# A change to a kernel

A Trainium2 kernel in Tile. Each change is traced through the code before it is run; then its result is given, and at the end why.

## The inputs

From the reference program:

~~~python
D_MODEL = 1024
BATCH = 1
SEQ = 2048
DEPTH = 1
DEC_BATCH = 1
DEC_SEQ = 32
PAST_LEN = 512
CHUNK = 64
N_META = 16
H_ATT = 4
D_QK = 64
D_V = 2 * D_QK
W_ATT = H_ATT * D_V
W_CONV = D_MODEL - W_ATT
CONV_W = 3
N_SPLIT = 8
W_IN = W_ATT * 4 + W_CONV * 4
N_BUCKETS = 32
MAX_DIST = 128
Q_BLOCK = 128
EPS = 1e-6
NEG = -1e30
SCALE = D_QK ** -0.5
kernel_name = "hybrid_diffattn_shortconv_stream_step"
f32 = jnp.float32
_drawn_inputs = setup_inputs
def setup_inputs(seed: int = 0) -> dict:
    key = jax.random.key(seed)
    ks = jax.random.split(key, 17)
    nrm = jax.random.normal
    return {
        "x_prompt": nrm(ks[0], (BATCH, SEQ, D_MODEL), f32),
        "x_sample": nrm(ks[1], (DEC_BATCH, DEC_SEQ, D_MODEL), f32),
        "cache_k": nrm(ks[2], (DEPTH, DEC_BATCH, N_META + PAST_LEN, H_ATT, 2 * D_QK), f32),
        "cache_v": nrm(ks[3], (DEPTH, DEC_BATCH, N_META + PAST_LEN, H_ATT, D_V), f32),
        "state_conv": nrm(ks[4], (DEPTH, DEC_BATCH, CONV_W - 1, W_CONV), f32),
        "meta_tokens": nrm(ks[5], (N_META, D_MODEL), f32),
        "rel_bias": 0.1 * nrm(ks[6], (N_BUCKETS, H_ATT), f32),
        "norm_g": 1.0 + 0.1 * nrm(ks[7], (DEPTH, D_MODEL), f32),
        "w_in": nrm(ks[8], (DEPTH, D_MODEL, W_IN), f32) * D_MODEL ** -0.5,
        "conv_w": nrm(ks[9], (DEPTH, CONV_W, W_CONV), f32) * CONV_W ** -0.5,
        "lambda_q1": 0.1 * nrm(ks[10], (DEPTH, D_QK), f32),
        "lambda_k1": 0.1 * nrm(ks[11], (DEPTH, D_QK), f32),
        "lambda_q2": 0.1 * nrm(ks[12], (DEPTH, D_QK), f32),
        "lambda_k2": 0.1 * nrm(ks[13], (DEPTH, D_QK), f32),
        "subln_g": 1.0 + 0.1 * nrm(ks[14], (DEPTH, D_V), f32),
        "w_out": nrm(ks[15], (DEPTH, W_ATT + W_CONV, D_MODEL), f32) * (W_ATT + W_CONV) ** -0.5,
        "final_g": 1.0 + 0.1 * nrm(ks[16], (D_MODEL,), f32),
    }
def setup_inputs(seed=0):
    import zlib
    import numpy as np
    out = dict(_drawn_inputs(seed))
    spreads = {}
    factors = {'rel_bias': 3.55, 'lambda_q1': 200.0, 'lambda_q2': 64.0, 'lambda_k2': 33.224}
    for name, (base, spread) in spreads.items():
        noise = np.random.default_rng([zlib.crc32(name.encode()), seed]).standard_normal(out[name].shape)
        drawn = base * np.exp(spread * noise) if base else spread * noise
        out[name] = __import__('jax').numpy.asarray(drawn.astype(out[name].dtype))
    for name, factor in factors.items():
        out[name] = (out[name] * factor).astype(out[name].dtype)
    return out
~~~

## The kernel

This version passes the check below.

~~~python
import math
from contextlib import ExitStack
import numpy as np
import concourse.bass as bass
import concourse.tile as tile
from concourse import mybir
from concourse.masks import make_identity
from concourse._compat import with_exitstack
F32 = mybir.dt.float32
F32R = mybir.dt.float32r
AF = mybir.ActivationFunctionType
ALU = mybir.AluOpType
AX = mybir.AxisListType
P = 128
D = 1024
KT = D // P
SEQ = 2048
NS = 32
NM = 16
NX = NS + NM
PAST = 512
H = 4
NK = NM + SEQ
QT = 512
NQ = SEQ // QT
EPS = 1e-6
NEG = -1e30
WIN = 256
LV = WIN + P - 1
NP = (12, 6)
CQ, CK, CV, CZ, CB, CC, CU, CG = range(0, 32, 4)
def rel_bucket(rel):
    n = np.abs(rel)
    nf = np.maximum(n, 1).astype(np.float32)
    large = 8 + (np.log(nf / np.float32(8)) / np.float32(math.log(16.0)) * np.float32(8)).astype(np.int32)
    return np.where(rel > 0, 16, 0) + np.where(n < 8, n, np.minimum(large, 15))
@with_exitstack
def hybrid_step(ctx: ExitStack, tc: tile.TileContext, x, xT, ckT, cv, scT, rel_bias, norm_g, w_in,
                conv_w, lam_in, subln_g, w_out, final_g, ohd,
                y_p, y_s, kT_p, v_p, cT_p, kT_s, v_s, cT_s):
    nc = tc.nc
    pool = lambda name, bufs, **kw: ctx.enter_context(tc.tile_pool(name=name, bufs=bufs, **kw))
    const = pool("const", 1)
    xp = pool("xp", 1)
    wp = pool("wp", 2)
    kv = pool("kv", 1)
    pp = pool("pp", 1)
    gp = pool("gp", 8)
    rp = pool("rp", 4)
    op = pool("op", 3)
    ap = pool("ap", 2)
    sm = pool("sm", 3)
    one = pool("one", 1)
    dram = pool("dram", 1, space=bass.MemoryType.DRAM)
    ps_j = pool("ps_j", 2, space=bass.MemoryType.PSUM)
    ps_s = pool("ps_s", 3, space=bass.MemoryType.PSUM)
    ps_t = pool("ps_t", 2, space=bass.MemoryType.PSUM)
    ps_o = pool("ps_o", 1, space=bass.MemoryType.PSUM)
    V, S, G, T = nc.vector, nc.scalar, nc.gpsimd, nc.tensor
    S.preload_act_table_set("natural_log_exp_and_others")
    f32 = lambda a: a.bitcast(F32) if a.dtype == F32R else a
    dma = lambda out, in_: nc.sync.dma_start(f32(out), f32(in_))
    g_tile = lambda n=564: gp.tile([P, 564], F32, tag="g", name="g")[:, :n]
    o_tile = lambda n=QT: op.tile([P, QT], F32, tag="o", name="o")[:, :n]
    r_tile = lambda n=560: rp.tile([P, 560], F32R, tag="r", name="r")[:, :n]
    ident = const.tile([P, P], F32, name="ident")
    make_identity(nc, ident)
    ones = const.tile([P, P], F32, name="ones")
    V.memset(ones, 1.0)
    ones_r = const.tile([P, P], F32R, name="ones_r")
    V.tensor_copy(ones_r, ones)
    ng = const.tile([P, KT], F32, name="ng")
    dma(ng, norm_g.rearrange("o (k p) -> p (o k)", p=P))
    cw = const.tile([P, 3, 4], F32, name="cw")
    dma(cw, conv_w.rearrange("o j (u p) -> p (o j) u", p=P))
    g2 = const.tile([P, 1], F32, name="g2")
    dma(g2, subln_g.rearrange("o p -> p o"))
    V.tensor_scalar(g2, g2, 0.8, None, op0=ALU.mult)
    hist = const.tile([P, 4, 2], F32, name="hist")
    V.memset(hist, 0.0)
    scs = const.tile([P, 4, 2], F32, name="scs")
    dma(scs, scT.rearrange("(u p) j -> p u j", p=P))
    am = [const.tile([96, 256], F32R, name=f"am{i}", tag=f"am{i}") for i in range(2)]
    ms = [const.tile([96, P], F32R, name=f"ms{i}", tag=f"ms{i}") for i in range(H)]
    for t_ in am + ms:
        V.memset(f32(t_), 0.0)
    xh, xl = {}, {}
    rbs = {}
    def x_stats(p):
        ssq = sm.tile([P, 8], F32, tag="ssq", name="ssq", bufs=1)
        for j in range(8):
            xr = one.tile([P, QT], F32, tag="xt", name="xr", bufs=4)
            r0 = NX + QT * p + P * (j // 2)
            dma(xr, x[r0:r0 + P, 512 * (j % 2):512 * (j % 2) + 512])
            S.activation(xr, xr, AF.Square, accum_out=ssq[:, j:j + 1])
        ssp, var, r, w = (sm.tile([P, 4], F32, tag=f"x{i}", name=f"x{i}", bufs=1) for i in range(4))
        V.tensor_reduce(ssp, ssq.rearrange("p (t i) -> p t i", i=2), op=ALU.add, axis=AX.X)
        rsqrt(r, ssp, var, w, 1.0 / D)
        return r
    def x_rms(p, r):
        rb = one.tile([P, NX + QT], F32, tag="rb", name="rb")
        pb = ps_j.tile([P, 512], F32, tag="pj", name="pb")
        dg = one.tile([P, QT], F32, tag="xt", name="dg", bufs=4)
        with tc.high_priority():
            V.tensor_tensor(by_tile(dg), ident.unsqueeze(1).broadcast_to([P, 4, P]),
                            r.unsqueeze(2).broadcast_to([P, 4, P]), op=ALU.mult)
            T.matmul(pb, lhsT=ones, rhs=dg, start=True, stop=True)
            S.copy(rb[:, :QT], pb)
        rbs[p] = rb
    def x_load(p):
        c0 = 0 if p == 0 else NX + QT * p
        tw = NX + QT if p == 0 else QT
        if p == 0:
            pss = [ps_s.tile([P, 512], F32, tag="s", name="pss")[:, :280] for _ in range(2)]
        for k in range(KT):
            xt = g_tile(tw) if p == 0 else one.tile([P, QT], F32, tag="xt", name="xt", bufs=4)
            dma(xt, xT[P * k:P * (k + 1), c0:c0 + tw])
            xh[k] = xp.tile([P, NX + QT], F32R, tag=f"xh{k}", name=f"xh{k}")
            xl[k] = xp.tile([P, NX + QT], F32R, tag=f"xl{k}", name=f"xl{k}")
            with tc.high_priority():
                S.activation(xh[k][:, :tw], xt, AF.Copy, scale=ng[:, k:k + 1])
                V.scalar_tensor_tensor(xl[k][:, :tw], xt, ng[:, k:k + 1], f32(xh[k][:, :tw]),
                                       op0=ALU.mult, op1=ALU.subtract)
            if p == 0:
                for i in range(2):
                    sq = pp.tile([P, 512], F32, tag="p0", name="sq", bufs=NP[0])[:, :280]
                    xi = xt[:, 280 * i:280 * (i + 1)]
                    (G if k % 2 else V).tensor_tensor(sq, xi, xi, op=ALU.mult)
                    T.matmul(pss[i], lhsT=ones, rhs=sq, start=(k == 0), stop=(k == KT - 1))
        if p == 0:
            rb = one.tile([P, NX + QT], F32, tag="rb", name="rb")
            for i in range(2):
                c = slice(280 * i, 280 * (i + 1))
                var, w = (pp.tile([P, 512], F32, tag="p1", name="xv", bufs=NP[1])[:, :280] for _ in range(2))
                rsqrt(rb[:, c], pss[i], var, w, 1.0 / D)
            rbs[0] = rb
    def rsqrt(r, ssum, var, w, scale):
        V.tensor_scalar(var, ssum, scale, EPS, op0=ALU.mult, op1=ALU.add)
        S.activation(r, var, AF.Ln)
        S.activation(r, r, AF.Exp, scale=-0.5)
        V.tensor_tensor(w, r, r, op=ALU.mult)
        V.tensor_tensor(w, w, var, op=ALU.mult)
        V.tensor_scalar(w, w, -0.5, 1.5, op0=ALU.mult, op1=ALU.add)
        V.tensor_tensor(r, r, w, op=ALU.mult)
    def softplus_neg(out, z):
        V.tensor_scalar(out, z, -1.0, 40.0, op0=ALU.mult, op1=ALU.min)
        S.activation(out, out, AF.Exp)
        S.activation(out, out, AF.Ln, bias=1.0)
        V.scalar_tensor_tensor(out, z, -1.0, out, op0=ALU.mult, op1=ALU.max)
    def proj(col, p, evac):
        wr = wp.tile([P, KT, P], F32, tag="wraw", name="wr")
        dma(wr, w_in[col])
        wh = wp.tile([P, KT, P], F32R, tag="wh", name="wh")
        wl = wp.tile([P, KT, P], F32R, tag="wl", name="wl")
        S.copy(wh, wr)
        (V if p == 0 and col in (CK, CV) else G).tensor_tensor(wl, wr, f32(wh), op=ALU.subtract)
        blks = [(0, 280), (280, 560)] if p == 0 else [(0, QT)]
        for b0, b1 in blks:
            ps = ps_j.tile([P, 512], F32, tag="pj", name="pj")[:, :b1 - b0]
            for k in range(KT):
                for i, (a, b) in enumerate(((wh, xh), (wh, xl), (wl, xh))):
                    T.matmul(ps, lhsT=a[:, k], rhs=b[k][:, b0:b1],
                             start=(k == 0 and i == 0), stop=(k == KT - 1 and i == 2))
            evac(ps, b0, b1)
    ksd = [dram.tile([2, P, NK], F32, name=f"ksd{h}", tag=f"ksd{h}") for h in range(H)]
    vd = [dram.tile([2, P, 16, P], F32, name=f"vd{h}", tag=f"vd{h}") for h in range(H)]
    cat = [dram.tile([P, 4, KT, P], F32, name=f"cat{p}", tag=f"cat{p}") for p in range(NQ)]
    cat_s = dram.tile([P, KT, NS], F32, name="cat_s")
    by_tile = lambda a: a.rearrange("p (t c) -> p t c", c=P)
    sig_l = {}
    def unit_a(h, p):
        tw = NX + QT if p == 0 else QT
        f0 = tw - QT
        k0 = 0 if p == 0 else NM + QT * p
        ks0 = NS if p == 0 else 0
        kn = tw - ks0
        st = {}
        k32, kh, kl = g_tile(tw), r_tile(tw), r_tile(tw)
        def ev_k(ps, b0, b1):
            V.tensor_tensor(k32[:, b0:b1], ps, rbs[p][:, b0:b1], op=ALU.mult)
            S.copy(kh[:, b0:b1], k32[:, b0:b1])
            G.tensor_tensor(kl[:, b0:b1], k32[:, b0:b1], f32(kh[:, b0:b1]), op=ALU.subtract)
        proj(CK + h, p, ev_k)
        dma(kT_p[h, :, k0:k0 + kn], k32[:, ks0:])
        ks = [kv.tile([P, NK], F32R, tag=f"ks{c}", name=f"ks{c}") for c in range(2)]
        for c in range(2):
            for i, src in enumerate((kh, kl)):
                if p > 0:
                    dma(ks[c][64 * i:64 * i + 64, :k0], ksd[h][i, 64 * c:64 * c + 64, :k0])
                dma(ks[c][64 * i:64 * i + 64, k0:k0 + kn], src[64 * c:64 * c + 64, ks0:])
        if p < NQ - 1:
            for i, src in enumerate((kh, kl)):
                dma(ksd[h][i, :, k0:k0 + kn], src[:, ks0:])
        st["ks"] = ks
        if p == 0:
            dma(kT_s[h], k32[:, :NS])
            kts = one.tile([P, PAST + NX], F32, tag="kts", name="kts")
            dma(kts[:, :PAST + NM], ckT[h])
            V.tensor_copy(kts[:, PAST + NM:], k32[:, :NS])
            st["kts"] = kts
        v32t = g_tile(tw)
        def ev_v(ps, b0, b1):
            V.tensor_tensor(v32t[:, b0:b1], ps, rbs[p][:, b0:b1], op=ALU.mult)
        proj(CV + h, p, ev_v)
        vh = kv.tile([P, 16, P], F32R, tag="vh", name="vh")
        vl = kv.tile([P, 16, P], F32R, tag="vl", name="vl")
        if p > 0:
            dma(vh[:, :4 * p], vd[h][0, :, :4 * p])
            dma(vl[:, :4 * p], vd[h][1, :, :4 * p])
        new = slice(4 * p, 4 * p + 4)
        pt = ps_j.tile([P, 512], F32, tag="pj", name="ptv").rearrange("p (j d) -> p j d", d=P)
        for j in range(4):
            T.transpose(pt[:, j], v32t[:, f0 + P * j:f0 + P * (j + 1)], ident)
        v32 = g_tile(512).rearrange("p (j d) -> p j d", d=P)
        S.copy(v32, pt)
        V.tensor_copy(vh[:, new], v32)
        G.tensor_tensor(vl[:, new], v32, f32(vh[:, new]), op=ALU.subtract)
        r0 = NM + QT * p
        dma(v_p[r0:r0 + QT, h].rearrange("(j q) d -> q j d", q=P), v32)
        if p < NQ - 1:
            dma(vd[h][0, :, new], vh[:, new])
            dma(vd[h][1, :, new], vl[:, new])
        if p == 0:
            pe = ps_j.tile([P, 512], F32, tag="pj", name="pte")[:NX, :P]
            T.transpose(pe, v32t[:, :NX], ident)
            ve = one.tile([NX, P], F32, tag="ve", name="ve")
            S.copy(ve, pe)
            dma(v_s[:, h], ve[:NS])
            dma(v_p[:NM, h], ve[NS:NX])
            m = ms[h]
            S.copy(m[32:48], pe[NS:NX])
            S.copy(m[0:16], pe[NS:NX])
            V.tensor_tensor(m[64:80], pe[NS:NX], f32(m[32:48]), op=ALU.subtract)
            cvt = one.tile([P, 5, P], F32, tag="cvt", name="cvt")
            dma(cvt[:, :4], cv[:PAST, h].rearrange("(j q) d -> q j d", q=P))
            dma(cvt[:NM, 4], cv[PAST:PAST + NM, h])
            dma(cvt[NM:NX, 4], ve[:NS])
            st["cvt"] = cvt
        st["v"] = (vh, vl)
        qh, ql, q32 = r_tile(tw), r_tile(tw), g_tile(tw)
        qs = None
        if p == 0:
            qs = one.tile([P, 2 * NS], F32, tag="qs", name="qs")
            G.memset(qs, 0.0)
        def ev_q(ps, b0, b1):
            V.scalar_tensor_tensor(q32[:, b0:b1], ps, 0.125, rbs[p][:, b0:b1], op0=ALU.mult, op1=ALU.mult)
            S.copy(qh[:, b0:b1], q32[:, b0:b1])
            G.tensor_tensor(ql[:, b0:b1], q32[:, b0:b1], f32(qh[:, b0:b1]), op=ALU.subtract)
            if p == 0 and b0 == 0:
                for c in range(2):
                    V.tensor_copy(qs[64 * c:64 * c + 64, NS * c:NS * (c + 1)], q32[64 * c:64 * c + 64, :NS])
        proj(CQ + h, p, ev_q)
        qd = []
        for c in range(2):
            pair = []
            for i, src in enumerate((qh, ql)):
                q2 = one.tile([P, QT], F32R, tag=f"q{c}{i}", name=f"q{c}{i}")
                for half in range(2):
                    dma(q2[64 * half:64 * half + 64], src[64 * c:64 * c + 64, f0:])
                pair.append(q2)
            qd.append(pair)
        st["q"] = qd
        st["qs"] = qs
        z32, l1 = g_tile(tw), g_tile(tw)
        def ev_z(ps, b0, b1):
            V.tensor_tensor(z32[:, b0:b1], ps, rbs[p][:, b0:b1], op=ALU.mult)
            softplus_neg(l1[:, b0:b1], z32[:, b0:b1])
        proj(CZ + h, p, ev_z)
        st["z"] = (z32, l1)
        return st
    def coefs(nm, l, nch, pn, lam=None):
        n = nm.shape[1]
        lam = lam2 if lam is None else lam
        cf = sm.tile([P, 2, 5], F32, tag="cf", name="cf")[:pn, :n, :nch]
        r = sm.tile([P, 2], F32, tag="r2", name="r2")[:pn, :n]
        if nch == 1:
            V.reciprocal(cf, l)
            V.tensor_tensor(cf, cf, lam[:pn].unsqueeze(2), op=ALU.mult)
            return cf
        M = sm.tile([P, 2], F32, tag="M2", name="M2")[:pn, :n]
        V.tensor_reduce(M, nm, op=ALU.min, axis=AX.X)
        V.tensor_tensor(nm, nm, M.unsqueeze(2).broadcast_to([pn, n, nch]), op=ALU.subtract)
        S.activation(nm, nm, AF.Exp, scale=-1.0)
        V.tensor_tensor(l, l, nm, op=ALU.mult)
        V.tensor_reduce(M, l, op=ALU.add, axis=AX.X)
        V.reciprocal(r, M)
        V.tensor_tensor(r, r, lam[:pn], op=ALU.mult)
        V.tensor_tensor(cf, nm, r.unsqueeze(2).broadcast_to([pn, n, nch]), op=ALU.mult)
        return cf
    def softmax_diff(pn, chunks, mm, bias):
        nch = len(chunks)
        nm = sm.tile([P, 2, 5], F32, tag="nm", name="nm")[:pn, :, :nch]
        l = sm.tile([P, 2, 5], F32, tag="l", name="l")[:pn, :, :nch]
        pr = []
        for j, (c0, w) in enumerate(chunks):
            pr.append([pp.tile([P, 512], F32, tag=f"p{c}", name=f"p{c}", bufs=NP[c])[:pn, :w] for c in range(2)])
            for c in range(2):
                s = ps_s.tile([P, 512], F32, tag="s", name="s")[:pn, :w]
                mm(c, s, c0, w)
                if j == nch - 1:
                    bias(s, w)
                V.tensor_reduce(nm[:, c, j:j + 1], s, op=ALU.max, axis=AX.X, negate=True)
                S.activation(pr[j][c], s, AF.Exp, bias=nm[:, c, j:j + 1], accum_out=l[:, c, j:j + 1])
        cf = coefs(nm, l, nch, pn)
        for j, (a0, a1) in enumerate(pr):
            G.tensor_scalar(a0, a0, cf[:, 0, j:j + 1], 1.0, op0=ALU.mult, op1=ALU.mult)
            V.scalar_tensor_tensor(a0, a1, cf[:, 1, j:j + 1], a0, op0=ALU.mult, op1=ALU.add)
        return [a0 for a0, _ in pr]
    def chunks_of(t):
        n = t + 1
        g = -(-(NM + P * n) // 512)
        cuts = [n * j // g for j in range(g + 1)]
        cols = [0] + [NM + P * c for c in cuts[1:]]
        return [(cols[j], cols[j + 1] - cols[j]) for j in range(g)]
    def cols(a, c, w):
        for (c0, cw_), tl in zip(*a):
            if c0 <= c and c + w <= c0 + cw_:
                return tl[:, c - c0:c - c0 + w]
    def post(n, o32, sq, z, l1, dst):
        sqh = op.tile([P, QT], F32R, tag="sqh", name="sqh", bufs=1)[:, :n]
        sql = op.tile([P, QT], F32R, tag="sql", name="sql", bufs=1)[:, :n]
        V.tensor_copy(sqh, sq)
        V.tensor_tensor(sql, sq, f32(sqh), op=ALU.subtract)
        ps = ps_o.tile([P, 512], F32, tag="po", name="pss")[:, :n]
        T.matmul(ps, lhsT=ones_r, rhs=sqh, start=True, stop=False)
        T.matmul(ps, lhsT=ones_r, rhs=sql, start=False, stop=True)
        f = o_tile(n)
        S.activation(f, ps, AF.Ln, scale=1.0 / P, bias=leps[:, 0:1])
        V.scalar_tensor_tensor(f, f, 0.5, l1, op0=ALU.mult, op1=ALU.add)
        S.activation(f, f, AF.Exp, scale=-1.0)
        V.scalar_tensor_tensor(o32, o32, g2[:, 0:1], f, op0=ALU.mult, op1=ALU.mult)
        G.tensor_tensor(o32, o32, z, op=ALU.mult)
        dma(dst, by_tile(o32) if n == QT else o32)
    def attend(h, p, st):
        (q0h, q0l), (q1h, q1l) = st["q"]
        qd = st["q"]
        ks, (vh, vl), (z32, l1) = st["ks"], st["v"], st["z"]
        f0 = NX if p == 0 else 0
        o32, sq = o_tile(), o_tile()
        for b in range(2):
            tl = [4 * p + 2 * b, 4 * p + 2 * b + 1]
            aa = []
            for t in tl:
                qs = slice(P * (t - 4 * p), P * (t - 4 * p + 1))
                def mm(c, ps, col, w):
                    T.matmul(ps, lhsT=qd[c][0][:, qs], rhs=ks[c][:, col:col + w], start=True, stop=False)
                    T.matmul(ps, lhsT=qd[c][1][:, qs], rhs=ks[c][:, col:col + w], start=False, stop=True)
                def bias(s, w):
                    lo = min(WIN, w)
                    V.tensor_tensor(s[:, w - lo:], s[:, w - lo:], bw[h][:, WIN - lo:], op=ALU.add)
                ch = chunks_of(t)
                aa.append((ch, softmax_diff(P, ch, mm, bias)))
            po = ps_o.tile([P, 512], F32, tag="po", name="po")[:, :256]
            npair = tl[0] // 2 + 1
            for j in range(npair):
                pt = ps_t.tile([P, 2, 256], F32, tag="pt", name="pt")
                last = j == npair - 1
                if last:
                    V.memset(pt[:, 1, :P], 0.0)
                for i in range(2):
                    for qi in range(2):
                        if last and i == 1 and qi == 0:
                            continue
                        T.transpose(pt[:, i, P * qi:P * (qi + 1)], cols(aa[qi], NM + P * (2 * j + i), P), ident)
                ah = ap.tile([P, 2, 256], F32R, tag="ah", name="ah")
                al = ap.tile([P, 2, 256], F32R, tag="al", name="al")
                S.copy(ah, pt)
                V.tensor_tensor(al, pt, f32(ah), op=ALU.subtract)
                for i in range(2):
                    kt = 2 * j + i
                    T.matmul(po, lhsT=vh[:, kt], rhs=ah[:, i], start=(kt == 0), stop=False)
                    T.matmul(po, lhsT=vh[:, kt], rhs=al[:, i], start=False, stop=False)
                    T.matmul(po, lhsT=vl[:, kt], rhs=ah[:, i], start=False, stop=False)
            pm = ps_t.tile([P, 2, 256], F32, tag="pt", name="pm")[:NM, 0]
            for qi in range(2):
                T.transpose(pm[:, P * qi:P * (qi + 1)], cols(aa[qi], 0, NM), ident)
            m = am[b]
            S.copy(m[0:16], pm)
            V.tensor_tensor(m[32:48], pm, f32(m[0:16]), op=ALU.subtract)
            S.copy(m[64:80], pm)
            T.matmul(po, lhsT=ms[h], rhs=m, start=False, stop=True)
            S.copy(o32[:, 256 * b:256 * (b + 1)], po)
            S.activation(sq[:, 256 * b:256 * (b + 1)], po, AF.Square)
        post(QT, o32, sq, z32[:, f0:], l1[:, f0:], cat[p][:, :, h])
    def attend_sample(h, st):
        kts, cvt, q2, (z32, l1) = st["kts"], st["cvt"], st["qs"], st["z"]
        n = PAST + NX
        m = 2 * NS
        chunks = [(0, 256), (256, n - 256)]
        bs = o_tile(160)[:m]
        for c in range(2):
            V.tensor_copy(bs[NS * c:NS * (c + 1)], bw[h][:NS, :160])
        nm = sm.tile([P, 1, 5], F32, tag="nms", name="nms", bufs=1)[:m, :, :2]
        l = sm.tile([P, 1, 5], F32, tag="ls", name="ls", bufs=1)[:m, :, :2]
        aa = []
        for j, (c0, w) in enumerate(chunks):
            s = ps_s.tile([P, 512], F32, tag="s", name="s")[:m, :w]
            T.matmul(s, lhsT=q2, rhs=kts[:, c0:c0 + w], start=True, stop=True)
            if j == 1:
                V.tensor_tensor(s[:, w - 160:], s[:, w - 160:], bs, op=ALU.add)
            V.tensor_reduce(nm[:, 0, j:j + 1], s, op=ALU.max, axis=AX.X, negate=True)
            a = pp.tile([P, 512], F32, tag="p0", name="as", bufs=NP[0])[:m, :w]
            S.activation(a, s, AF.Exp, bias=nm[:, 0, j:j + 1], accum_out=l[:, 0, j:j + 1])
            aa.append(a)
        cf = coefs(nm, l, 2, m, lam_s)
        for j, a in enumerate(aa):
            V.tensor_scalar(a, a, cf[:, 0, j:j + 1], None, op0=ALU.mult)
        pt = ps_t.tile([P, 5, m], F32, tag="pt", name="pts")
        aT = one.tile([P, 5, m], F32, tag="aTs", name="aTs")
        for j in range(5):
            kn = P if j < 4 else NX
            T.transpose(pt[:kn, j], cols((chunks, aa), P * j, kn), ident[:m, :m])
        S.copy(aT[:, :4], pt[:, :4])
        S.copy(aT[:NX, 4], pt[:NX, 4])
        po = ps_o.tile([P, 512], F32, tag="po", name="pos")[:, :m]
        for j in range(5):
            kn = P if j < 4 else NX
            T.matmul(po, lhsT=cvt[:kn, j], rhs=aT[:kn, j], start=(j == 0), stop=(j == 4))
        o32, sq = o_tile(m), o_tile(NS)
        S.copy(o32, po)
        o32 = o32[:, :NS], o32[:, NS:]
        V.tensor_tensor(o32[0], o32[0], o32[1], op=ALU.add)
        S.activation(sq, o32[0], AF.Square)
        post(NS, o32[0], sq, z32[:, :NS], l1[:, :NS], cat_s[:, h])
    def unit_c(u, p):
        tw = NX + QT if p == 0 else QT
        bn = tw + 4 if p == 0 else tw + 2
        ch = g_tile(bn)
        hp = NS + 2 if p == 0 else 0
        V.tensor_copy(ch[:, hp:hp + 2], hist[:, u])
        if p == 0:
            V.tensor_copy(ch[:, 0:2], scs[:, u])
        c32 = g_tile(tw)
        def ev_c(ps, b0, b1):
            V.tensor_tensor(c32[:, b0:b1], ps, rbs[p][:, b0:b1], op=ALU.mult)
            G.tensor_tensor(c32[:, b0:b1], c32[:, b0:b1], rbs[p][:, b0:b1], op=ALU.mult)
        proj(CC + u, p, ev_c)
        def spans(b0, b1):
            if p > 0:
                return [(b0, b1, 2)]
            return ([(b0, NS, 2), (NS, b1, 4)] if b0 == 0 else [(b0, b1, 4)])
        def ev_u(ps, b0, b1):
            for s0, s1, off in spans(b0, b1):
                V.tensor_tensor(ch[:, s0 + off:s1 + off], ps[:, s0 - b0:s1 - b0], c32[:, s0:s1], op=ALU.mult)
        proj(CU + u, p, ev_u)
        V.tensor_copy(hist[:, u], ch[:, bn - 2:])
        if p == 0:
            dma(cT_s[P * u:P * (u + 1)], ch[:, NS:NS + 2])
        if p == NQ - 1:
            dma(cT_p[P * u:P * (u + 1)], ch[:, bn - 2:])
        yc = g_tile(bn - 2)
        V.tensor_scalar(yc, ch[:, :bn - 2], cw[:, 0, u:u + 1], None, op0=ALU.mult)
        V.scalar_tensor_tensor(yc, ch[:, 1:bn - 1], cw[:, 1, u:u + 1], yc, op0=ALU.mult, op1=ALU.add)
        V.scalar_tensor_tensor(yc, ch[:, 2:], cw[:, 2, u:u + 1], yc, op0=ALU.mult, op1=ALU.add)
        t4 = g_tile(tw)
        for s0, s1, off in (spans(0, tw)):
            G.tensor_tensor(yc[:, s0 + off - 2:s1 + off - 2], yc[:, s0 + off - 2:s1 + off - 2], rbs[p][:, s0:s1],
                            op=ALU.mult)
        def ev_b(ps, b0, b1):
            for s0, s1, off in spans(b0, b1):
                V.tensor_tensor(t4[:, s0:s1], ps[:, s0 - b0:s1 - b0], yc[:, s0 + off - 2:s1 + off - 2], op=ALU.mult)
        proj(CB + u, p, ev_b)
        e, zc = g_tile(tw), g_tile(tw)
        def ev_g(ps, b0, b1):
            eb = e[:, b0:b1]
            V.tensor_tensor(zc[:, b0:b1], ps, rbs[p][:, b0:b1], op=ALU.mult)
            softplus_neg(eb, zc[:, b0:b1])
            S.activation(eb, eb, AF.Exp, scale=-1.0)
            G.tensor_tensor(zc[:, b0:b1], zc[:, b0:b1], t4[:, b0:b1], op=ALU.mult)
        proj(CG + u, p, ev_g)
        V.tensor_tensor(t4, zc, e, op=ALU.mult)
        dma(cat[p][:, :, 4 + u], by_tile(t4[:, tw - QT:]))
        if p == 0:
            dma(cat_s[:, 4 + u], t4[:, :NS])
    bw = []
    lam2 = const.tile([P, 2], F32, name="lam2")
    leps = const.tile([P, 1], F32, name="leps")
    lam_s = const.tile([2 * NS, 1], F32, name="lam_s")
    def prep_small():
        rbt = const.tile([32, H], F32, name="rbt")
        dma(rbt, rel_bias)
        oh = g_tile(LV)[:32]
        dma(oh, ohd)
        for h in range(H):
            pv = ps_j.tile([P, 512], F32, tag="pj", name="pv")[:, :LV]
            T.matmul(pv, lhsT=rbt[:, h:h + 1].broadcast_to([32, P]), rhs=oh, start=True, stop=True)
            bvec = g_tile(LV)
            S.copy(bvec, pv)
            bd = dram.tile([P, LV + 1], F32, name=f"bd{h}", tag=f"bd{h}")
            dma(bd[:, :LV], bvec)
            w = const.tile([P, WIN], F32, name=f"bw{h}", tag=f"bw{h}")
            src = bd[:, :]
            toep = bass.AP(tensor=src.tensor, offset=src.offset + P - 1, ap=[[LV, P], [1, WIN]])
            dma(w, toep)
            V.tensor_scalar(w[:64, 192:], w[:64, 192:], NEG, None, op0=ALU.add)
            bw.append(w)
        lt = g_tile(256).rearrange("p (a d) -> p a d", d=64)
        dma(lt, lam_in.rearrange("a d -> (a d)").partition_broadcast(P).rearrange("p (a d) -> p a d", d=64))
        V.tensor_tensor(lt[:, 0], lt[:, 0], lt[:, 1], op=ALU.mult)
        V.tensor_tensor(lt[:, 2], lt[:, 2], lt[:, 3], op=ALU.mult)
        ls = const.tile([P, 2], F32, name="ls")
        V.tensor_reduce(ls[:, 0:1], lt[:, 0], op=ALU.add, axis=AX.X)
        V.tensor_reduce(ls[:, 1:2], lt[:, 2], op=ALU.add, axis=AX.X)
        S.activation(ls, ls, AF.Exp)
        sg = const.tile([P, 2], F32, name="sg")
        V.tensor_tensor(lam2[:, 1:2], ls[:, 1:2], ls[:, 0:1], op=ALU.subtract)
        V.tensor_scalar(lam2[:, 1:2], lam2[:, 1:2], -(0.8 - 0.6), None, op0=ALU.add)
        V.memset(lam2[:, 0:1], 1.0)
        V.tensor_scalar(sg[:, 0:1], lam2[:, 1:2], -1.0, 1.0, op0=ALU.mult, op1=ALU.max)
        V.tensor_tensor(sg[:, 0:1], sg[:, 0:1], lam2[:, 1:2], op=ALU.max)
        V.reciprocal(sg[:, 1:2], sg[:, 0:1])
        V.tensor_scalar(lam2, lam2, sg[:, 1:2], None, op0=ALU.mult)
        for c in range(2):
            V.tensor_copy(lam_s[NS * c:NS * (c + 1)], lam2[NS * c:NS * (c + 1), c:c + 1])
        V.tensor_tensor(leps, sg[:, 1:2], sg[:, 1:2], op=ALU.mult)
        V.tensor_scalar(leps, leps, EPS, None, op0=ALU.mult)
    y0 = [dram.tile([P, 512], F32, name=f"y0_{t}", tag=f"y0_{t}") for t in range(17)]
    ssq0 = const.tile([P, 17], F32, name="ssq0")
    def w_half(n):
        if n == 0:
            his = [xp.tile([P, NX + QT], F32R, tag=f"xh{k}", name=f"woh{k}")[:, :512] for k in range(KT)]
            los = [xp.tile([P, NX + QT], F32R, tag=f"xl{k}", name=f"wol{k}")[:, :512] for k in range(KT)]
        else:
            ks = [kv.tile([P, NK], F32R, tag=f"ks{c}", name=f"wo{c}") for c in range(2)]
            his = [ks[k // 4][:, 512 * (k % 4):512 * (k % 4 + 1)] for k in range(KT)]
            los = [r_tile(512) for _ in range(4)]
            los += [one.tile([P, QT], F32R, tag=f"q{c}{i}", name=f"wq{c}{i}") for c in range(2) for i in range(2)]
        for k in range(KT):
            wr = g_tile(512) if n == 1 and k >= 4 else one.tile([P, QT], F32, tag="xt", name="wr", bufs=4)
            dma(wr, w_out[P * k:P * (k + 1), 512 * n:512 * (n + 1)])
            S.copy(his[k], wr)
            V.tensor_tensor(los[k], wr, f32(his[k]), op=ALU.subtract)
        return his, los
    def load_cat(t, rows, spare=False):
        ct = wp.tile([P, KT, P], F32, tag="wraw", name="ct")
        dma(ct[:, :, :rows], cat_s if t == 16 else cat[t // 4][:, t % 4])
        if spare:
            hl = [[pp.tile([P, 4, P], F32R, tag="p0", name="cs", bufs=NP[0]) for _ in range(2)] for _ in range(2)]
            for i, (chh, cll) in enumerate(hl):
                c = ct[:, 4 * i:4 * i + 4, :rows]
                S.copy(chh[:, :, :rows], c)
                V.tensor_tensor(cll[:, :, :rows], c, f32(chh[:, :, :rows]), op=ALU.subtract)
            return [[t_[:, k] for t_ in (hl[0][j], hl[1][j]) for k in range(4)] for j in range(2)]
        chh = wp.tile([P, KT, P], F32R, tag="wh", name="chh")
        S.copy(chh[:, :, :rows], ct[:, :, :rows])
        if t == 16:
            V.tensor_tensor(chh[:, :, rows:2 * rows], ct[:, :, :rows], f32(chh[:, :, :rows]), op=ALU.subtract)
            return [[chh[:, k] for k in range(KT)], None]
        cll = wp.tile([P, KT, P], F32R, tag="wl", name="cll")
        G.tensor_tensor(cll[:, :, :rows], ct[:, :, :rows], f32(chh[:, :, :rows]), op=ALU.subtract)
        return [[a[:, k] for k in range(KT)] for a in (chh, cll)]
    def half_product(y, c, w, rows, ssq):
        chh, cll = c
        ps = ps_j.tile([P, 512], F32, tag="pj", name="po")
        if cll is None:
            for k in range(KT):
                for i in range(2):
                    T.matmul(ps[:2 * rows], lhsT=chh[k][:, :2 * rows], rhs=w[i][k],
                             start=(k == 0 and i == 0), stop=(k == KT - 1 and i == 1))
            lo = g_tile(512)[:rows]
            S.copy(lo, ps[rows:2 * rows])
            V.tensor_tensor(y, lo, y, op=ALU.add)
        ps = ps[:rows]
        for k in range(KT if cll is not None else 0):
            for i, (a, b) in enumerate(((chh, w[0]), (cll, w[0]), (chh, w[1]))):
                T.matmul(ps, lhsT=a[k][:, :rows], rhs=b[k], start=(k == 0 and i == 0), stop=(k == KT - 1 and i == 2))
        V.tensor_tensor(y, ps, y, op=ALU.add)
        S.activation(g_tile(512)[:rows], y, AF.Square, accum_out=ssq)
    def rows_of(t):
        return (NS, 0) if t == 16 else (P, NX + P * t)
    def out_first(ts, w):
        for t in ts:
            rows, x0 = rows_of(t)
            c = load_cat(t, rows)
            y = g_tile(512)[:rows]
            dma(y, x[x0:x0 + rows, :512])
            half_product(y, c, w, rows, ssq0[:rows, t:t + 1])
            dma(y0[t][:rows], y)
    def out_rest(ts, done, w0):
        w1 = w_half(1)
        fg = [pp.tile([P, 512], F32, tag="p1", name="fg", bufs=NP[1]) for _ in range(2)]
        for n in range(2):
            dma(fg[n], final_g[512 * n:512 * (n + 1)].partition_broadcast(P))
        for t in ts:
            rows, x0 = rows_of(t)
            c = load_cat(t, rows, ts.index(t) % 2 == 1)
            y = [pp.tile([P, 512], F32, tag="p0", name="y", bufs=NP[0])[:rows] for _ in range(2)]
            if t in done:
                dma(y[0], y0[t][:rows])
            else:
                dma(y[0], x[x0:x0 + rows, :512])
                half_product(y[0], c, w0, rows, ssq0[:rows, t:t + 1])
            dma(y[1], x[x0:x0 + rows, 512:])
            ss = sm.tile([P, 1], F32, tag="ss", name="ss")[:rows]
            half_product(y[1], c, w1, rows, ss)
            var, rs, w = (sm.tile([P, 1], F32, tag=f"y{i}", name=f"y{i}")[:rows] for i in range(3))
            V.tensor_tensor(ss, ss, ssq0[:rows, t:t + 1], op=ALU.add)
            rsqrt(rs, ss, var, w, 1.0 / D)
            dst = y_s if t == 16 else y_p[P * t:P * (t + 1)]
            for n in range(2):
                V.scalar_tensor_tensor(y[n], y[n], rs, fg[n][:rows], op0=ALU.mult, op1=ALU.mult)
                dma(dst[:, 512 * n:512 * (n + 1)], y[n])
    after = (((0,), (1,), (2, 3), ()), ((0,), (1,), (2,), (3,)))
    x_load(0)
    for p in range(NQ):
        for h in range(H):
            st = unit_a(h, p)
            if h == 1 and p < NQ - 1:
                r = x_stats(p + 1)
            if p == 0 and h == 0:
                prep_small()
            if h == H - 1 and p < NQ - 1:
                x_rms(p + 1, r)
                x_load(p + 1)
            attend(h, p, st)
            if p == 0:
                attend_sample(h, st)
            for u in after[p == NQ - 1][h]:
                unit_c(u, p)
    w0 = w_half(0)
    first = list(range(12))
    out_first(first, w0)
    out_rest(list(range(12)) + [12, 13, 14, 15, 16], first, w0)
_INS = ["x", "xT", "ckT", "cv", "scT", "rel_bias", "norm_g", "w_in", "conv_w", "lam_in", "subln_g", "w_out",
        "final_g", "ohd"]
_OUTS = [(SEQ, D), (NS, D), (H, P, NK), (NK, H, P), (512, 2), (H, P, NS), (NS, H, P), (512, 2)]
def _layout(i):
    a = {k: np.asarray(v) for k, v in i.items()}
    x = np.concatenate([a["x_sample"][0], a["meta_tokens"], a["x_prompt"][0]], axis=0)
    rel = np.arange(LV) - (LV - P)
    oh = np.zeros((32, LV), np.float32)
    oh[rel_bucket(rel), np.arange(LV)] += 1
    oh[15] -= 1
    d = {
        "x": x, "xT": x.T,
        "ckT": a["cache_k"][0, 0].transpose(1, 2, 0),
        "cv": a["cache_v"][0, 0],
        "scT": a["state_conv"][0, 0].T,
        "w_in": a["w_in"][0].reshape(KT, P, 32, P).transpose(2, 1, 0, 3),
        "lam_in": np.concatenate([a[k] for k in ("lambda_q1", "lambda_k1", "lambda_q2", "lambda_k2")]),
        "w_out": a["w_out"][0],
        "ohd": oh,
    }
    for k in ("rel_bias", "norm_g", "conv_w", "subln_g", "final_g"):
        d[k] = a[k]
    return {k: np.ascontiguousarray(d[k]) for k in _INS}
def kernel(**inputs):
    import concourse.bacc as bacc
    from concourse.bass_utils import run_bass_kernel_spmd
    nc = bacc.Bacc("TRN2", target_bir_lowering=False, num_devices=1)
    arrays, args = {}, []
    for name, v in _layout(inputs).items():
        arrays[f"in_{name}"] = v
        args.append(nc.dram_tensor(f"in_{name}", v.shape, mybir.dt.from_np(v.dtype), kind="ExternalInput").ap())
    for i, shape in enumerate(_OUTS):
        args.append(nc.dram_tensor(f"out_{i}", shape, F32, kind="ExternalOutput").ap())
    with tile.TileContext(nc, schedule_with_timeline_sim=True) as tc:
        hybrid_step(tc, *args)
    r = run_bass_kernel_spmd(nc, [arrays], core_ids=[0])
    o = [np.asarray(r.results[0][f"out_{i}"]) for i in range(len(_OUTS))]
    c = np.ascontiguousarray
    return (o[0][None], o[1][None],
            c(o[2].transpose(2, 0, 1))[None, None], o[3][None, None], c(o[4].T)[None, None],
            c(o[5].transpose(2, 0, 1))[None, None], o[6][None, None], c(o[7].T)[None, None])
~~~

## The check

Each version is built for the chip and then run in the instruction-level simulator with its race detector on. The run must end, and the outputs must be finite and agree with the reference within bounds. A version can fail by a data race, a semaphore race, a deadlock, NaN or inf, wrong values, a read of memory that it has not written, or a refusal by the build. The simulator fills memory that was never written with NaN and refuses most reads of bytes that still belong to an earlier tile. Tile gives a tile its slot at its first write; tiles of one tag take their slots in the order in which the code first writes them, while other ready work may be reordered; a deadlock over slots is found when the kernel is built.

## Change 1, to the kernel above

~~~diff
--- before.py
+++ after.py
@@ -27,7 +27,7 @@
 NEG = -1e30
 WIN = 256
 LV = WIN + P - 1
-NP = (12, 6)
+NP = (12, 4)
 CQ, CK, CV, CZ, CB, CC, CU, CG = range(0, 32, 4)
 def rel_bucket(rel):
     n = np.abs(rel)
@@ -45,7 +45,7 @@
     wp = pool("wp", 2)
     kv = pool("kv", 1)
     pp = pool("pp", 1)
-    gp = pool("gp", 8)
+    gp = pool("gp", 6)
     rp = pool("rp", 4)
     op = pool("op", 3)
     ap = pool("ap", 2)
@@ -150,8 +150,8 @@
     def proj(col, p, evac):
         wr = wp.tile([P, KT, P], F32, tag="wraw", name="wr")
         dma(wr, w_in[col])
-        wh = wp.tile([P, KT, P], F32R, tag="wh", name="wh")
-        wl = wp.tile([P, KT, P], F32R, tag="wl", name="wl")
+        wh = wp.tile([P, KT, P], F32R, tag="wh", name="wh", bufs=3)
+        wl = wp.tile([P, KT, P], F32R, tag="wl", name="wl", bufs=3)
         S.copy(wh, wr)
         (V if p == 0 and col in (CK, CV) else G).tensor_tensor(wl, wr, f32(wh), op=ALU.subtract)
         blks = [(0, 280), (280, 560)] if p == 0 else [(0, QT)]
@@ -541,12 +541,12 @@
                 S.copy(chh[:, :, :rows], c)
                 V.tensor_tensor(cll[:, :, :rows], c, f32(chh[:, :, :rows]), op=ALU.subtract)
             return [[t_[:, k] for t_ in (hl[0][j], hl[1][j]) for k in range(4)] for j in range(2)]
-        chh = wp.tile([P, KT, P], F32R, tag="wh", name="chh")
+        chh = wp.tile([P, KT, P], F32R, tag="wh", name="chh", bufs=3)
         S.copy(chh[:, :, :rows], ct[:, :, :rows])
         if t == 16:
             V.tensor_tensor(chh[:, :, rows:2 * rows], ct[:, :, :rows], f32(chh[:, :, :rows]), op=ALU.subtract)
             return [[chh[:, k] for k in range(KT)], None]
-        cll = wp.tile([P, KT, P], F32R, tag="wl", name="cll")
+        cll = wp.tile([P, KT, P], F32R, tag="wl", name="cll", bufs=3)
         G.tensor_tensor(cll[:, :, :rows], ct[:, :, :rows], f32(chh[:, :, :rows]), op=ALU.subtract)
         return [[a[:, k] for k in range(KT)] for a in (chh, cll)]
     def half_product(y, c, w, rows, ssq):
~~~

### Trace

**Step 1, the hunks.**
1. `NP = (12, 4)`: tag `p1` in `pp` falls from 6 slots to 4. Its users are `xv` in `x_load(0)`, the `c == 1` tiles of `softmax_diff`, and `fg` in `out_rest`. Tag `p0` stays at 12.
2. `gp = pool("gp", 6)`: tag `g` falls from 8 slots to 6. Every `g_tile` uses it.
3. `proj`: tags `wh` and `wl` get `bufs=3` (the pool default is 2). `wraw` stays at 2.
4. `load_cat`: the same `bufs=3` for `chh` and `cll`, tags `wh` and `wl`.

**Step 2, space.** Per partition, `p1` loses 2 × 512 × 4 = 4096 bytes and `g` loses 2 × 564 × 4 = 4512. `wh` and `wl` each gain one slot of 8 × 128 × 4 = 4096, so 8192 in all. The net is 416 bytes fewer before padding. Growth is not a concern here.

**Step 3, tags `wh` and `wl`.** Do all call sites of a tag agree on the slot count? The sites are `proj` (`wh`, `wl`) and `load_cat` (`chh`, `cll`), and all four now say `bufs=3`. The `spare` branch uses `p0` instead. Contents and shapes are unchanged, and one more slot only lets a later weight tile start earlier. Nothing is lost.

**Step 4, tag `g` with 6 slots.** How many `g` tiles must be held together at a first write?
- `x_load(0)`: one `xt` per `k`, with no later use across trips.
- `unit_a`: `k32` is last read before `v32t` is written. `v32t` and `v32` overlap, making 2. `q32` follows, then `z32` and `l1`, which live until `post`.
- `prep_small` at p=0, h=0: `z32`, `l1`, `oh` and one `bvec`, making 4; later `lt` with `z32` and `l1`, making 3.
- `unit_c`: `ch` with `c32`, then `ch` with `yc`, then `yc` with `t4`, then `t4`, `zc`, `e`. The peak is 3, since `post` precedes it in the code.
- `half_product`: `y` and a scratch tile, or `y` and `lo`. The peak is 2.

The peak of 4 fits in 6, so this hunk leaves slots to spare.

**Step 5, tag `p1`, the small users.** `x_load(0)` takes `var, w` for each of two halves, 2 needed together, both finished after `rsqrt`. `fg` takes 2 and keeps them to the end of `out_rest`, where no further `p1` tile is written. Both fit in 4.

**Step 6, tag `p1` in `softmax_diff`.** Are there ever more than 4 chunks? The count is `g = -(-(NM + P * n) // 512)` with `n = t + 1`.
- t=0: 144 columns, g=1.
- t=7: 1040 columns, g=3.
- t=12: 1680 columns, g=4; t=14: 1936 columns, g=4.
- t=15: 16 + 2048 = 2064 columns, g=5, because 4 × 512 = 2048 is 16 short.

The cuts for t=15 are 0, 3, 6, 9, 12, 16, giving widths 400, 384, 384, 384, 512. The five columns of `nm` and `l`, `[P, 2, 5]`, agree with this.

**Step 7, can the first four `p1` tiles be freed before the fifth is written?** For each chunk, `S.activation(pr[j][c], s, AF.Exp, ... accum_out=l[:, c, j:j + 1])` is the first write. The last read of `a1` is `V.scalar_tensor_tensor(a0, a1, cf[:, 1, j:j + 1], a0, ...)`, in the second loop, after `cf = coefs(nm, l, nch, pn)`.

In `coefs`, `V.tensor_tensor(l, l, nm, op=ALU.mult)` reads all five columns of `l`, and `V.tensor_reduce(M, l, op=ALU.add, axis=AX.X)` sums them. Column 4 of `l` for c=1 comes only from the activation that writes the fifth `p1` tile.

So at p=3, b=1, t=15: tiles j=0..3 hold the 4 slots until their reads, those reads need `cf`, `cf` needs `l[:, 1, 4]`, and that needs the activation into tile j=4, which needs a slot. The cycle runs through true data dependences, so reordering other ready work cannot open it.

**Step 8, `p0` beside it.** At t=15 `aa` holds four `a0` tiles from t=14 and five more are written, 9 of 12. `p0` is not a second cause.

**Step 9, weighing.** The `wh`/`wl` and `g` hunks close. The `p1` hunk leaves 4 slots where the last query tile of each head in the last pass needs 5 at once. It does not depend on timing, and slots are settled at build. The forecast is a slot deadlock found when the kernel is built, before any simulated value matters.

Verdict before the run: it deadlocks (chance of passing: 2 in 100).

### Result

The version deadlocked.

~~~text
DeadlockException: Deadlock detected!
Tile woh0_13271 (needed by I-13289, InstTensorCopy from kernel.py::531) is waiting for a slot of tag 'xh0' of pool 'xp' (bufs=1); all of that tag's slots are held by xh0_9218.
Tile wr_13303 (needed by I-13304, InstDMACopy from kernel.py::62) is waiting for a slot of tag 'xt' of pool 'one' (bufs=4); all of that tag's slots are held by wr_13287, wr_13291, wr_13295, wr_13299.
Tile woh1_13272 (needed by I-13293, InstTensorCopy from kernel.py::531) is waiting for a slot of tag 'xh1' of pool 'xp' (bufs=1); all of that tag's slots are held by xh1_9224.
Tile woh2_13273 (needed by I-13297, InstTensorCopy from kernel.py::531) is waiting for a slot of tag 'xh2' of pool 'xp' (bufs=1); all of that tag's slots are held by xh2_9230.
Tile woh3_13274 (needed by I-13301, InstTensorCopy from kernel.py::531) is waiting for a slot of tag 'xh3' of pool 'xp' (bufs=1); all of that tag's slots are held by xh3_9236.
Tile vh_10679 (needed by I-10681, InstDMACopy from kernel.py::62) is waiting for a slot of tag 'vh' (without tag= or offset=, a tile's tag is its name) of pool 'kv' (bufs=1); all of that tag's slots are held by vh_9788.
Tile vl_10680 (needed by I-10682, InstDMACopy from kernel.py::62) is waiting for a slot of tag 'vl' (without tag= or offset=, a tile's tag is its name) of pool 'kv' (bufs=1); all of that tag's slots are held by vl_9789.
Tile pt_10335 (needed by I-10336, InstMatmult from kernel.py::364) is waiting for a slot of tag 'pt' (without tag= or offset=, a tile's tag is its name) of pool 'ps_t' (bufs=2); all of that tag's slots are held by pt_10305, pt_10320.
Tile p1_10270 (needed by I-10282, InstActivation from kernel.py::303) is waiting for a slot of tag 'p1' (without tag= or offset=, a tile's tag is its name) of pool 'pp' (bufs=4); all of that tag's slots are held by p1_10222, p1_10234, p1_10246, p1_10258.
[cut]
~~~

## Trying a fix

Step 7 found it: `p1_10270` at I-10282 is the fifth `c == 1` tile, and `p1_10222`, `p1_10234`, `p1_10246`, `p1_10258` hold all four slots. The other printed waits likely follow; the list is cut. `p1` needs five slots; `p0` can yield one, needing nine by step 8.

~~~diff
--- before.py
+++ after.py
@@ -28,5 +28,5 @@
 WIN = 256
 LV = WIN + P - 1
-NP = (12, 4)
+NP = (11, 5)
 CQ, CK, CV, CZ, CB, CC, CU, CG = range(0, 32, 4)
 def rel_bucket(rel):
~~~

Five `p1` slots let the fifth activation write, so `coefs` can finish and all five tiles are released. Both tags use 2048-byte slots, so the space total stays that of change 1, below the passing kernel's; five beside twelve would have added 2048 bytes. `p0` at 11 covers nine in attention and six in one trip of `out_rest`. `g` peaks at four of six. A hidden second slot fault is the remaining, small risk. Chance of passing: 93 in 100.

The patched version passed the check.

The pass confirms that five `p1` slots end the deadlock, and that eleven `p0` slots suffice in the simulator; the patched version was not run on a chip. The patch cures the fault. It gives up half of the cut in `p1` and takes one slot from `p0`, which leaves less room for a later `p0` tile to start early. The run tested the `g`, `wh` and `wl` hunks only together, so none is proven alone.

## Why change 1 failed

The deciding rule comes from the code's data dependences and the stated slot rule: a tile takes its slot at its first write, and a held slot must be released before another tile can take it. A tag therefore needs as many slots as it has tiles that must be held at once. Here no `c == 1` tile of a query tile can have its last read before all of them are written, so that is one per chunk. Before the change, the six slots of `NP = (12, 6)` covered the five chunks of t=15.

On a chip. The build stops while the instructions are being ordered, so no program exists and nothing reaches a chip.

The trace in hindsight. Step 7 decided it, resting on step 6's count of five chunks at t=15. One detail of step 4 is false: `lo` is written only for t=16, in `out_rest`, where `y` is a `p0` tile, so `y` and `lo` are not two `g` tiles; the peak is unchanged. Step 2's net of 416 bytes, step 4's peak of 4 `g` tiles and step 8's 9 of 12 `p0` tiles recount correctly, though step 4 leaves out the `g_tile(512)` of `w_half(1)`, one at a time. The patched version keeps `g` at 6 and `wh` and `wl` at 3 and passes, which agrees with steps 3 and 4; with `p0` at 11, step 8's nine still fit.

To carry over. When a change lowers a tag's slot count, go through all code that writes the tag, each loop at its largest trip, and count at each first write the tiles that must still be held, the new one and those from earlier code included. Look above all where a reduction over all of them stands between the writes and the last reads.
